# A change to a kernel

A Trainium2 kernel in raw Bass. Each change is traced through the code before it is run; then its result is given, and at the end why.

## The inputs

From the reference program:

~~~python
D_MODEL = 1024
BATCH = 1
SEQ = 256
DEPTH = 2
EPS = 1e-6
GLA_HEADS = 4
GLA_DK = 128
GLA_DV = 256
GLA_GATE_RANK = 16
GLA_GATE_TAU = 16.0
GLA_CHUNK = 64
GLA_PROJ = GLA_HEADS * (2 * GLA_DK + 2 * GLA_DV) + GLA_GATE_RANK
SWA_HEADS = 16
SWA_KV_HEADS = 4
SWA_GROUP = SWA_HEADS // SWA_KV_HEADS
SWA_HEAD_DIM = 64
SWA_WINDOW = 128
SWA_BLOCK = 128
ROT_DIM = SWA_HEAD_DIM // 4
ROPE_THETA = 500000.0
PEER_HEADS = 8
PEER_N_KEYS = 128
PEER_EXPERTS = PEER_N_KEYS * PEER_N_KEYS
PEER_TOPK = 16
PEER_QDIM = 256
PEER_BLOCK = 128
DEPTH_2 = 1
RET_HEADS = 4
RET_DK = 256
RET_DV = 256
RET_CHUNK = 128
MLA_HEADS = 8
MLA_NOPE = 128
MLA_ROPE = 64
MLA_V = 128
MLA_Q_LORA = 384
MLA_KV_LORA = 256
ATTN_BLOCK = 128
ROPE_THETA_2 = 10000.0
N_GROUPS = 4
EXPERTS_PER_GROUP = 8
TOP_K = 2
D_EXPERT = 256
RET_QK_W = RET_HEADS * RET_DK
RET_V_W = RET_HEADS * RET_DV
MLA_V_W = MLA_HEADS * MLA_V
IN_W = sum(SPLITS)
_drawn_inputs = setup_inputs
def setup_inputs(seed=0):
    out = dict(first_inputs(seed))
    for name, value in second_inputs(seed + 1).items():
        if name != "x":
            out[name + "_2"] = value
    return out
def setup_inputs(seed=0):
    import zlib
    import numpy as np
    out = dict(_drawn_inputs(seed))
    spreads = {}
    factors = {'norm_g': 3.077,
     'gla_b_g2': 3.75,
     'gla_norm_g': 5.56,
     'kv_mod_b': 4.792,
     'kv_norm_g': 8.0,
     'swa_sinks': 6.986,
     'norm1_2': 7.397,
     'norm2_2': 4.484,
     'q_norm_2': 8.0,
     'kv_norm_2': 8.0,
     'b_grp_2': 8.0,
     'b_exp_2': 6.089,
     'final_norm_2': 2.844}
    for name, (base, spread) in spreads.items():
        noise = np.random.default_rng([zlib.crc32(name.encode()), seed]).standard_normal(out[name].shape)
        drawn = base * np.exp(spread * noise) if base else spread * noise
        out[name] = __import__('jax').numpy.asarray(drawn.astype(out[name].dtype))
    for name, factor in factors.items():
        out[name] = (out[name] * factor).astype(out[name].dtype)
    return out
~~~

## The kernel

This version passes the check below. Parts that the changes do not touch are left out, as marked.

~~~python
from contextlib import ExitStack
import numpy as np
import concourse.bass as bass
from concourse import mybir
F32 = mybir.dt.float32
F32R = mybir.dt.float32r
I32 = mybir.dt.int32
U32 = mybir.dt.uint32
ALU = mybir.AluOpType
ACT = mybir.ActivationFunctionType
AX = mybir.AxisListType
P = 128
D = 1024
T = 256
DC = D // P
TT = T // P
# ... lines 17 to 20 left out
SH, SKV, SHD = 16, 4, 64
PH, NK, TOPK = 8, 128, 16
# ... lines 23 to 26 left out
NE = NG * EG
HG = 4
NEG = -1.0e30
# ... lines 30 to 40 stand in the diff
V_FIRST = 16
N_V = NK
V_ROWS = 3 * NK // 2
# ... lines 44 to 49 left out
MODS_DOWN = ((56, 88), (104, 136))
MODS_UP = (((40, 56), (88, 104)), ((136, 152),))
UP_ROWS = 16
UP_FROM = tuple(NK - 2 * UP_ROWS * len(segs) for segs in MODS_UP)
UP_DONE = tuple(UP_ROWS * sum(len(segs) for segs in MODS_UP[:l]) for l in range(3))
MODS_MOE = (152, 160)
BLOCKS = TT * 2
STEPS = NE + BLOCKS - 1
# ... lines 58 to 60 left out
SPLIT = [(name, k) for name, first, last in
# ... lines 62 to 75 left out
N_SLOTS = sum(n for _, n in STREAM)
# ... lines 77 to 85 left out
def offsets(table):
    at, out = 0, {}
# ... lines 88 to 109 left out
def shape_constants():
# ... lines 111 to 115 left out
    c["iota"] = np.tile(r, (P, 1))
# ... lines 117 to 154 left out
        for jb, lo in ((0, 0), (1, P)):
# ... lines 156 to 158 left out
    c["slots"] = np.tile(np.arange(BLOCKS * P), (P, 1))
# ... lines 160 to 163 left out
def block_program(nc, stream, vecs, xin, pos, wg2, subk, consts, consts_g, consts_s, consts2, consts_e, out):
    ctx = ExitStack()
    with ctx:
        def sb(name, shape, dt=F32):
            return ctx.enter_context(nc.sbuf_tensor(name, shape, dt))
        ring_all = sb("ring", [P, RING, CH])
        ring = [ring_all[:, i, :] for i in range(RING)]
        xT = sb("xT", [P, DC, T])
        hT = sb("hT", [P, DC, T])
        modv = sb("modv", [P, 160])
# ... lines 174 to 180 left out
        rs = sb("rs", [P, T])
        mean = sb("mean", [P, 4, T])
        route = mean[:, 0:3, :]
# ... lines 184 to 192 stand in the diff
        ARENA = NK * T
        N_LOADS = 5
        ROUTE_TILE = 56
        arena_at = nc.sbuf_base
        arena = sb("arena", [P, ARENA])
        def rounded(name, at, n):
            return nc.alloc_sbuf_tensor_at(name, [P, n], F32R, offset=arena_at + 4 * at)[:, :]
        bank = [ctx.enter_context(nc.psum_tensor(f"bank{i}", [P, 512], F32)) for i in range(8)]
        root = bank[6][:, T:2 * T]
        def V(name):
            return vec[:, VO[name][0]:VO[name][1]]
        def C(name):
            return cst[:, CO[name][0]:CO[name][1]]
        ident, ones, iota = C("ident"), C("ones"), C("iota")
        one_col = C("cols")[:, 4:5]
# ... lines 208 to 219 left out
        def sem(name):
            if name not in sems:
                sems[name] = ctx.enter_context(nc.semaphore(name))
            return sems[name]
        counts = {}
        def signal(name):
            counts[name] = counts.get(name, 0) + 1
            return sem(name)
        def signalled(name):
            return counts[name]
# ... lines 230 to 239 left out
        def head_rows(h, heads):
            per = heads // DC
# ... lines 242 to 245 left out
        ring_free = sem("ring_free")
        up_landed = [sem(f"up_landed{i}") for i in range(2)]
# ... lines 248 to 305 left out
        W = arena[:, 0:NK * T].rearrange("p (i t) -> p i t", i=NK)
# ... lines 307 to 365 left out
        E.upto, E.before = rope_c[:, 0:NE], rope_c[:, NE:2 * NE]
# ... lines 367 to 371 left out
        E.row = rope_s[:, 180:180 + STEPS]
        E.steps = rs[:, 0:5 * 36].bitcast(I32).rearrange("p (r s) -> p r s", r=5)
        UP_ROW, DOWN_ROW, BLOCK_NO, SLOT_AT, GATE_AT = range(5)
        E.slots = mean[:, 1:4, :].rearrange("p a t -> p (a t)")[:, CEO["slots"][0]:CEO["slots"][1]]
# ... lines 376 to 378 left out
        E.first = rounded("e_first", 18 * CH, CH).rearrange("p (a s) -> p a s", a=2)
        E.sort = rounded("e_sort", 19 * CH, CH).rearrange("p (a s) -> p a s", a=2)
        E.back = a_parts[:, :, :, :].rearrange("p x a t -> p (x a) t")
# ... lines 382 to 409 left out
        def v_used(sp, n, c, it=0):
# ... lines 411 to 426 left out
        def mod_parts(seg):
            if seg == MODS_GLA:
                return [arena[:, 2 * CH + i * P:2 * CH + (i + 1) * P] for i in range(24)]
            if seg == MODS_MOE:
                return [arena[:, ARENA - 3 * CH + i * P:ARENA - 3 * CH + (i + 1) * P] for i in range(8)]
            return [hT[:, 4 + i, 0:P] for i in range(4)]
        def first_buffer(i):
            return arena[:, 5 * CH + (i % 2) * CH:5 * CH + (i % 2 + 1) * CH]
        def first_part(i):
            return arena[:, 7 * CH + i * P:7 * CH + (i + 1) * P]
# ... lines 437 to 443 stand in the diff
            def slots(it, lo, hi):
                for k in range(lo, hi):
                    s = (at + k) % RING
                    sp.wait_ge(ring_free, it * RING + (at + k + 1))
                    sp.dma_start(ring[s][:, :], stream[it * RING + (main_row(at) + k)]).then_inc(landed[s], 16)
# ... lines 449 to 468 stand in the diff
                if RING <= i < RING + FIRST_MODS:
                    m = i - RING
                    if m in DIRECT_MODS:
                        sp.wait_ge(sem("first_direct"), DIRECT_MODS.index(m) + 1)
                    else:
                        sp.wait_ge(sem("first_product"), SUMMED_MODS.index(m) + 1)
# ... lines 475 to 477 left out
            def loads(first, last):
                whole = (last - first) // RING
                row = main_row(first)
                with sp.Fori(0, whole) as r:
                    for s in range(RING):
                        slot_ = (first + s) % RING
# ... lines 484 to 487 left out
            def mod_load(seg, m):
                j = mod_number(m)
                if m >= seg[0] + 2:
                    sp.wait_ge(sem("mod_made"), j - 1)
                sp.dma_start(mod_buffers(seg)[j % 2], stream[mod_row(m)]).then_inc(mod_landed[j % 2], 16)
            def loads_with_mods(first, last, seg, m, at):
                for i in range(first, last):
                    load(i)
                    for _ in range(at.count(i)):
                        mod_load(seg, m)
                        m += 1
                return m
# ... lines 500 to 514 stand in the diff
                for c in range(V_FIRST, V_FIRST + DRING):
                    if c % DRING < DRING - RING:
                        sp.wait_ge(sem(f"{n}_gated"), RING * (c % DRING + 1))
                    else:
                        v_used(sp, n, c - DRING)
                    v_load(c)
# ... lines 521 to 537 left out
            at = [8, 10, 14, gla + 1] + [gla + 2 + 3 * i // 2 for i in range(14)] + [gla + 27] * 6
# ... lines 539 to 570 left out
            row = step_row(UP_ROW, 1)
            for u in (2, 3):
                up_load(u, bass.ds(row, 4))
            row = step_row(UP_ROW, 2)
# ... lines 575 to 579 left out
            for p in range(3, STEPS):
                row = step_row(UP_ROW, p)
# ... lines 582 to 584 left out
                row = step_row(DOWN_ROW, p - 1)
# ... lines 586 to 589 left out
            row = step_row(DOWN_ROW, STEPS - 1)
# ... lines 591 to 817 left out
        def peer_pe(pe, l):
# ... lines 819 to 822 left out
            for a in range(TT):
                for h in range(PH):
# ... lines 825 to 829 left out
                    for half in range(2):
                        mm = pe.matmul(t[:, half * NK:(half + 1) * NK], R.q[:, 2 * h + half, a * P:(a + 1) * P],
                                       R.subk[:, half, :], start=True, stop=True)
# ... lines 833 to 835 left out
            up_pe(pe, l, 0, ROUTE_TILE)
            pe.wait_ge(sem(f"{n}_picked"), TT)
            for a in range(TT):
# ... lines 839 to 881 stand in the diff
                        w = w_parts[half % HALVES]
                        for q in range(4):
                            ws = slice(q * P, (q + 1) * P)
                            for i, (wp, hp) in enumerate(((0, 0), (0, 1), (1, 0))):
                                mm = pe.matmul(bank[k][:, 0:T], w[:, wp, ws], h_parts[:, hp, 4 * j + q, :],
                                               start=(j == 0 and q == 0 and i == 0),
                                               stop=(j == 1 and q == 3 and i == 2))
                                if j == 0 and q == 0 and i == 0:
                                    mm.then_inc(ring_free, 1)
                        mm.then_inc(sem(f"{n}_half_free"), 1)
                    if rows is not None and k % 2:
                        i = k // 2
                        pe.wait_ge(sem("up_made"), it * 2 + (UP_DONE[l] + UP_ROWS * rows + i + 1))
                        column(pe, bank[7][:, bass.ds(it * 2 + (UP_ROWS * rows + i), 1)], up_part(i)).then_inc(sem("up_column"), 1)
# ... lines 896 to 901 stand in the diff
                          start=False, stop=False, skip_group_check=True)
            with pe.Fori(0, NK // 16) as it:
                for k in range(16):
                    for e in range(2):
                        half = 2 * k + e
                        pe.wait_ge(sem(f"{n}_low"), it * 32 + (2 * NK + half + 1))
# ... lines 908 to 940 left out
        def attention_pe(pe, n, heads, vcols, vtok):
            def turned(h):
# ... lines 943 to 961 left out
        def swa_pe(pe):
# ... lines 963 to 981 left out
            def scores(h, t):
                c, rows = h // 2, slice((h % 2) * SHD, (h % 2 + 1) * SHD)
# ... lines 984 to 1345 left out
        def peer_act(act, l):
            n = f"p{l}"
            evict_split(act, evictions(act, f"peer{l}_q", f"{n}_q", lambda j: R.q[:, j, :], 16))
            base = MO[f"peer{l}_u"][0]
            def high(i_k, count, landing, table):
                slot_ = (table + i_k) % RING
                act.wait_ge(landed[slot_], landing)
                for j in range(2):
                    half = 2 * i_k + j
# ... lines 1355 to 1363 stand in the diff
                for h in range(PH):
                    copy_act(act, R.s[:, a, 2 * h:2 * h + 2, :], f"{n}_s{a}{h}",
                             lambda t: t[:, 0:2 * NK].rearrange("p (g n) -> p g n", g=2))
# ... lines 1367 to 1400 stand in the diff
                for j in range(2):
                    half = 2 * k + j
                    act.wait_ge(sem(f"{n}_parts_free"), it * 32 + (half + 1))
# ... lines 1404 to 1410 stand in the diff
                               ACT.Copy).then_inc(sem(f"{n}_ahigh"), 1)
            for k in range(16):
                down_high(k)
            with act.Fori(0, NK // 16 - 1) as it:
# ... lines 1415 to 1435 left out
        def attention_copies_act(act, n, heads, split):
            def out(h):
                act.wait_ge(full_sem(f"{n}_o{h}"), filled(f"{n}_o{h}"))
                rows, c = head_rows(h, heads)
# ... lines 1440 to 1463 left out
        def mix_act(act):
# ... lines 1465 to 1486 left out
            at = work.index(next(of for of in work if of[0] == ("gate_r", 0)))
            first, second = work[at][1], work[at + 1][1]
# ... lines 1489 to 1533 left out
            def high(u):
                act.wait_ge(sem(f"v_landed{u % RAWS}"), V_LANDED[0] + 16 * (u // RAWS + 1))
                if u >= PARTED:
                    act.wait_ge(sem("e_half"), u - PARTED + 1)
                for s in (slice(0, 2), slice(2, 4)):
                    act.activation(E.hl[u % PARTED][:, 0, s, :], E.raw[:, u % RAWS, s, :], ACT.Copy).then_inc(sem("e_high"), 1)
# ... lines 1540 to 1635 left out
            dve.tensor_tensor(t, r, r, ALU.mult).then_inc(signal("dve_step"), 1)
            dve.wait_ge(sem("dve_step"), signalled("dve_step"))
            dve.scalar_tensor_tensor(t, t, -0.5, m, ALU.mult, ALU.mult).then_inc(signal("dve_step"), 1)
            dve.wait_ge(sem("dve_step"), signalled("dve_step"))
            dve.scalar_tensor_tensor(r if out is None else out, t, 1.5, r, ALU.add, ALU.mult).then_inc(signal("dve_step"), 1)
            dve.wait_ge(sem("dve_step"), signalled("dve_step"))
# ... lines 1642 to 1654 left out
            dve.tensor_scalar(w, mean[:, 0, :], EPS, None, ALU.mult).then_inc(signal("dve_step"), 1)
            dve.wait_ge(sem("dve_step"), signalled("dve_step"))
# ... lines 1657 to 1664 left out
            dve.wait_ge(sem("dve_step"), signalled("dve_step"))
# ... lines 1666 to 1670 left out
                dve.tensor_copy(h_parts[:, 0, cs, :], src[:, cs, :]).then_inc(signal("dve_step"), 1)
                dve.wait_ge(sem("dve_step"), signalled("dve_step"))
# ... lines 1673 to 1677 left out
            dve.tensor_copy(h_parts[:, 0, 0:4, :], A.o[:, 0:4, :]).then_inc(signal("dve_step"), 1)
            dve.wait_ge(sem("dve_step"), signalled("dve_step"))
# ... lines 1680 to 1705 left out
                dve.tensor_scalar(tmp, r, lim, step, op, ALU.mult).then_inc(signal("dve_step"), 1)
                dve.wait_ge(sem("dve_step"), signalled("dve_step"))
                dve.tensor_tensor(r, r, tmp, ALU.add).then_inc(signal("dve_step"), 1)
                dve.wait_ge(sem("dve_step"), signalled("dve_step"))
            dve.tensor_scalar(r, r, PI_IN, -PI_IN, ALU.min, ALU.max).then_inc(signal("dve_step"), 1)
            dve.wait_ge(sem("dve_step"), signalled("dve_step"))
# ... lines 1712 to 1726 left out
                    dve.tensor_tensor(buf[:, 0:w], buf[:, 0:w], buf[:, w:2 * w], ALU.add).then_inc(signal("dve_step"), 1)
                    dve.wait_ge(sem("dve_step"), signalled("dve_step"))
# ... lines 1729 to 1732 left out
            dve.tensor_tensor(modv[:, 0:FIRST_MODS], t[:, 0:FIRST_MODS], V("mod_b")[:, 0:FIRST_MODS], ALU.add).then_inc(free_sem("mod"), 1)
# ... lines 1734 to 1738 left out
            dve.tensor_tensor(modv[:, at], tile_of(f"mods{g}")[:, 0:8], V("mod_b")[:, at], ALU.add).then_inc(free_sem(f"mods{g}"), 1)
# ... lines 1740 to 1744 left out
            dve.tensor_copy(ang, posi).then_inc(signal("dve_step"), 1)
            dve.wait_ge(sem("dve_step"), signalled("dve_step"))
            dve.tensor_scalar(ang, ang, inv, None, ALU.mult).then_inc(signal("dve_step"), 1)
            dve.wait_ge(sem("dve_step"), signalled("dve_step"))
            dve.tensor_scalar(k.bitcast(I32), ang, 1.0 / TWO_PI, None, ALU.mult).then_inc(signal("dve_step"), 1)
            dve.wait_ge(sem("dve_step"), signalled("dve_step"))
            dve.tensor_copy(kf, k.bitcast(I32)).then_inc(signal("dve_step"), 1)
            dve.wait_ge(sem("dve_step"), signalled("dve_step"))
            for c in (C1, C2, C3):
                dve.scalar_tensor_tensor(ang, kf, -c, ang, ALU.mult, ALU.add).then_inc(signal("dve_step"), 1)
                dve.wait_ge(sem("dve_step"), signalled("dve_step"))
            wrap(dve, ang, kf)
            dve.tensor_scalar(rope_s[:, :], ang, 1.0, None, ALU.mult).then_inc(signal("dve_step"), 1)
            dve.wait_ge(sem("dve_step"), signalled("dve_step"))
            dve.tensor_scalar(rope_c[:, :], ang, TWO_PI / 4, None, ALU.add).then_inc(signal("dve_step"), 1)
            dve.wait_ge(sem("dve_step"), signalled("dve_step"))
# ... lines 1761 to 1763 left out
            dve.tensor_scalar(rope_s[:, :], rope_s[:, :], sign, None, ALU.mult).then_inc(signal("dve_step"), 1)
            dve.wait_ge(sem("dve_step"), signalled("dve_step"))
        def gains_dve(dve, which):
            for i, g, at in which:
                dve.scalar_tensor_tensor(gain[:, i, :], modv[:, at:at + 8], 1.0, V(g), ALU.add, ALU.mult).then_inc(signal("dve_step"), 1)
            dve.wait_ge(sem("dve_step"), signalled("dve_step"))
        def exp_dve(dve, dst, x, tmp, tmp2):
            k = tmp.bitcast(I32)
            dve.tensor_scalar(k, x, 1.0 / LN2, None, ALU.mult).then_inc(signal("dve_step"), 1)
            dve.wait_ge(sem("dve_step"), signalled("dve_step"))
            dve.tensor_copy(tmp2, k).then_inc(signal("dve_step"), 1)
            dve.wait_ge(sem("dve_step"), signalled("dve_step"))
            dve.scalar_tensor_tensor(x, tmp2, -LN2_HI, x, ALU.mult, ALU.add).then_inc(signal("dve_step"), 1)
            dve.wait_ge(sem("dve_step"), signalled("dve_step"))
            dve.scalar_tensor_tensor(x, tmp2, -LN2_LO, x, ALU.mult, ALU.add).then_inc(signal("dve_step"), 1)
            dve.wait_ge(sem("dve_step"), signalled("dve_step"))
            dve.tensor_scalar(k, tmp2, 127.0, None, ALU.add).then_inc(signal("dve_step"), 1)
            dve.wait_ge(sem("dve_step"), signalled("dve_step"))
# ... lines 1782 to 1793 left out
        def gla_dve(dve):
# ... lines 1795 to 1838 left out
            for n in range(NCH - 1):
                for h in range(GH):
# ... lines 1841 to 1845 left out
                    else:
                        ins = dve.scalar_tensor_tensor(new, G.st[:, h, n % 2, :], G.dec[:, h, n:n + 1], t[:, 0:GDV],
# ... lines 1848 to 1852 left out
            for h in range(GH):
                dve.wait_ge(sem("g_sq"), h + 1)
                ins = dve.tensor_tensor(G.o[:, 2 * h:2 * h + 2, :], bank[4 + h][:, :].rearrange("p (e t) -> p e t", e=2),
# ... lines 1856 to 1874 left out
                    dve.tensor_tensor(G.o[:, 2 * h:2 * h + 2, :], G.o[:, 2 * h:2 * h + 2, :],
                                      r[:, h % 2:h % 2 + 1, :].broadcast_to([P, 2, T]), ALU.mult).then_inc(signal("g_y"), 1)
            for g in (3, 4):
# ... lines 1878 to 1910 stand in the diff
            values_p = bank[7][:, TOPK:TOPK + 256].rearrange("p (g k) -> p g k", g=16)
            parts_dve(dve, n, f"{l}b")
            for j in range(2, 16):
                split_lows(dve, f"peer{l}_q", j)
            dve.tensor_copy(iota16, iota[:, 0:TOPK]).then_inc(signal("dve_step"), 1)
            dve.wait_ge(sem("dve_step"), signalled("dve_step"))
            for a in range(TT):
# ... lines 1918 to 2008 left out
                dve.tensor_tensor(w3, w3,
                                            R.sum[:, 8:16].unsqueeze(2).broadcast_to([P, PH, TOPK]), ALU.mult).then_inc(signal(f"{n}_picked"), 1)
                dve.wait_ge(sem(f"{n}_picked"), signalled(f"{n}_picked"))
            for a in range(TT):
                dve.wait_ge(sem("turned"), TT * l + a + 1)
# ... lines 2014 to 2057 stand in the diff
                    dve.wait_ge(sem(f"{n}_high"), it * 32 + (2 * NK + half + 1))
                    w = d_parts[half % DHALVES]
                    dve.tensor_tensor(w[:, 1, :], v_slot(l, k)[:, j * 512:(j + 1) * 512],
                                      w[:, 0, :].bitcast(F32), ALU.subtract).then_inc(sem(f"{n}_low"), 1)
                dve.wait_ge(sem(f"{n}_ahigh"), it * 16 + (k + 1))
                dve.tensor_tensor(a_parts[:, k % 2, 1, :], W[:, bass.ds(it * 16 + k, 1), :].rearrange("p i t -> p (i t)"),
                                  a_parts[:, k % 2, 0, :].bitcast(F32), ALU.subtract).then_inc(sem(f"{n}_gated"), 1)
# ... lines 2065 to 2072 left out
            lo, hi = MODS_DOWN[l]
# ... lines 2074 to 2261 left out
        def moe_dve(dve):
# ... lines 2263 to 2301 left out
            def step(ins):
                ins.then_inc(signal("dve_step"), 1)
                dve.wait_ge(sem("dve_step"), signalled("dve_step"))
# ... lines 2305 to 2372 left out
            def low(u):
                for i, s in enumerate((slice(0, 2), slice(2, 4))):
                    dve.wait_ge(sem("e_high"), 2 * u + i + 1)
                    ins = dve.tensor_tensor(E.hl[u % PARTED][:, 1, s, :], E.raw[:, u % RAWS, s, :],
                                            E.hl[u % PARTED][:, 0, s, :].bitcast(F32), ALU.subtract)
                ins.then_inc(sem("e_low"), 1)
            def hidden(p):
                at = dve.value_load(E.steps[0:1, GATE_AT, p:p + 1], min_val=0, max_val=BLOCKS * NE - 1)
# ... lines 2381 to 2406 left out
            def y_low(c):
                cs = slice(c * P, (c + 1) * P)
                dve.wait_ge(sem("e_yhigh"), c + 1)
                dve.tensor_tensor(E.yp[1][:, :, cs], E.y[:, :, cs], E.yp[0][:, :, cs].bitcast(F32), ALU.subtract).then_inc(sem("e_ylow"), 1)
# ... lines 2411 to 2413 left out
            for c in range(DC):
                if c + 3 < DC:
                    y_low(c + 3)
# ... lines 2417 to 2442 stand in the diff
            c2_b = cact[:, 8:16].unsqueeze(2).broadcast_to([P, DC, P])
            for lo, hi, c in ((0, 2, c_b), (2, 8, c2_b if l else c_b)):
                with pool.Fori(0, hi - lo) as it:
                    for i in range(4):
                        j = j0 + 4 * lo + i
                        mod_pool(pool, seg, i, j, c, it)
        def moe_pool(pool):
            for a in range(TT):
                for h in range(2):
                    tile, ds = f"e_xt{a}{h}", slice(h * 512, (h + 1) * 512)
# ... lines 2453 to 2455 left out
            for u in range(2):
                for i, s in enumerate((slice(0, 2), slice(2, 4))):
                    pool.wait_ge(sem("e_high"), 2 * u + i + 1)
                    ins = pool.tensor_tensor(E.hl[u][:, 1, s, :], E.raw[:, u, s, :], E.hl[u][:, 0, s, :].bitcast(F32), ALU.subtract)
# ... lines 2460 to 2465 left out
            for p in range(1, STEPS):
                at = pool.value_load(E.steps[0:1, SLOT_AT, p:p + 1], min_val=0, max_val=(BLOCKS - 1) * P)
# ... lines 2468 to 2475 left out
        def mod_pool(pool, seg, i, j, c_b, it=None):
            buf, part = mod_buffers(seg)[j % 2], mod_parts(seg)[i % len(mod_parts(seg))]
            b3 = buf.rearrange("p (k n) -> p k n", k=DC)
            step = lambda k: 3 * j + k if it is None else it * 12 + (3 * j + k)
# ... lines 2480 to 2623 left out
~~~

## The check

Each version is built for the chip and then run in the instruction-level simulator with its race detector on. The run must end, and the outputs must be finite and agree with the reference within bounds. A version can fail by a data race, a semaphore race, a deadlock, NaN or inf, wrong values, a read of memory that it has not written, or a refusal by the build. The simulator fills memory that was never written with NaN and refuses most reads of bytes that still belong to an earlier tile. The race detector takes semaphore waits and drains, with what follows from them, as order. Queue order serves between TensorE's matmuls and transposes, except in the row-tile case below; on another engine it does not order a compute instruction's write after an earlier compute instruction's read, whatever the distance. It also counts as data races, when nothing orders them, two engines on one PSUM bank and 32-partition quadrant, reads included; two matmuls from different row tiles of one tiling mode into one bank and quadrant; and two Pool instructions in which different Q7 cores both read or both write the same 16 partitions, the cores being counted from each operand's start partition. A wait on an engine's compute instruction covers its earlier compute instructions. Most reads of SBUF or PSUM bytes last written under another tensor's name are refused, padding included.

## Change 1, to the kernel above

~~~diff
--- before.py
+++ after.py
@@ -30,11 +30,9 @@
 LOW = -3.0e38
 RING = 4
 HALVES = 4
-TURN = 16
-GROUPS = TURN // 4
-SCALED_G = (0, 2)
-PICKED_G = (1, 3)
-RELU_G = 3
+GROUP = 4
+GROUPS = T // GROUP
+TABLE_TILE = NK - GROUPS
 CH = 1024
 DHALVES = 8
 DRING = 8
@@ -184,9 +182,9 @@
         h_parts = sb("h_parts", [P, 2, DC, T], F32R)
         w_all = sb("w_parts", [P, HALVES, 2, CH // 2], F32R)
         w_parts = [w_all[:, i, :, :] for i in range(HALVES)]
-        hot1 = hT[:, :, :].rearrange("p s (k n) -> p (s k) n", k=2)
-        hot2 = h_parts[:, 0, :, :].rearrange("p s (k n) -> p (s k) n", k=2)
         a_parts = sb("a_parts", [P, 2, 2, T], F32R)
+        hot1 = hT[:, 4:8, :].rearrange("p s (k n) -> p (s k) n", k=2)
+        hot2 = a_parts[:, :, :, :].rearrange("p x a t -> p (x a t)").rearrange("p (s n) -> p s n", n=P)
         spare = h_parts[:, :, :, :].rearrange("p a c t -> p (a c t)")
         d_parts = [w_parts[i][:, :, :] for i in range(HALVES)]
         d_parts += [spare[:, i * CH:(i + 1) * CH].rearrange("p (a n) -> p a n", a=2) for i in range(DHALVES - HALVES)]
@@ -437,7 +435,7 @@
         def mod_number(m):
             return m - FIRST_MODS - sum(hi - lo for segs in MODS_UP for lo, hi in segs if m >= hi)
         def up_buffer(i):
-            return hT[:, 4 * i:4 * i + 4, :].rearrange("p c t -> p (c t)")
+            return hT[:, 2 * i:2 * i + 2, :].rearrange("p c t -> p (c t)")
         def up_part(i):
             return rs[:, i * P:(i + 1) * P]
         def up_loads(sp, l):
@@ -449,20 +447,21 @@
             for n, (lo, hi) in enumerate(MODS_UP[l]):
                 at = MO[f"peer{l}_u"][0] + UP_FROM[l] + 2 * UP_ROWS * n
                 row, done = mod_row(lo), UP_DONE[l] + UP_ROWS * n
-                for i in range(2):
-                    if n == 0:
-                        sp.wait_ge(ring_free, at - RING)
-                    if done:
-                        sp.wait_ge(sem("up_made"), done - 1 + i)
-                    sp.dma_start(up_buffer(i), stream[row + 3 * i]).then_inc(up_landed[i], 16)
                 if n == 0:
                     slots(-1, 0, RING)
+                for k in range(4):
+                    r, i = k // 2, k % 2
+                    slots(0, k, k + 1)
+                    if done + r:
+                        sp.wait_ge(sem("up_made" if i else "up_half"), done + r)
+                    sp.dma_start(up_buffer(i), stream[row + 3 * r, :, i * 512:(i + 1) * 512]).then_inc(up_landed[i], 16)
                 with sp.Fori(0, UP_ROWS // 2 - 1) as it:
-                    for i in range(2):
-                        slots(it, 2 * i, 2 * i + 2)
-                        sp.wait_ge(sem("up_made"), it * 2 + (done + i + 1))
-                        sp.dma_start(up_buffer(i), stream[it * 6 + (row + 3 * (i + 2))]).then_inc(up_landed[i], 16)
-                slots(UP_ROWS // 2 - 1, 0, RING)
+                    for k in range(4):
+                        r, i = k // 2, k % 2
+                        slots(it, RING + k, RING + k + 1)
+                        sp.wait_ge(sem("up_made" if i else "up_half"), it * 2 + (done + 2 + r))
+                        sp.dma_start(up_buffer(i), stream[it * 6 + (row + 3 * (2 + r)), :, i * 512:(i + 1) * 512])\
+                          .then_inc(up_landed[i], 16)
         @block.sync
         def _(sp):
             def load(i, row=None):
@@ -500,15 +499,15 @@
             def v_loads(l):
                 n, base, seg = f"p{l}", SO[f"peer{l}_v"][0], MODS_DOWN[l]
                 j0, row0 = mod_number(seg[0]), mod_row(seg[0])
-                def v_load(c):
+                def v_load(c, row=True):
                     sp.dma_start(v_slot(l, c), stream[base + 3 * (c // 2) + c % 2]).then_inc(v_landed(c), 16)
-                    if c % 4 == 3:
+                    if row and c % 4 == 3:
                         mod_load(seg, seg[0] + c // 4)
                 for c in range(RING):
                     sp.wait_ge(sem(f"{n}_low"), 2 * (NK - RING + c + 1))
-                    if c == RING - 1:
-                        sp.wait_ge(sem(f"{n}_table_free"), GROUPS + T // 4)
-                    v_load(c)
+                    v_load(c, False)
+                sp.wait_ge(sem(f"{n}_applied"), GROUPS + 2)
+                mod_load(seg, seg[0])
                 for c in range(RING, V_FIRST):
                     v_used(sp, n, c - RING)
                     v_load(c)
@@ -839,43 +838,35 @@
                 for k in range(3):
                     mm = pe.transpose(bank[4 + a][:, k * P:(k + 1) * P], R.pick[:, a, k, :], ident)
                 mm.then_inc(sem("turned"), 1)
-            if UP_FROM[l] > ROUTE_TILE:
-                up_pe(pe, l, ROUTE_TILE, UP_FROM[l])
+            up_pe(pe, l, ROUTE_TILE, TABLE_TILE)
             if l == 0:
                 pe.sem_inc(sem("up_column"), 2)
-            for i in range(len(MODS_UP[l])):
-                first = UP_FROM[l] + 2 * UP_ROWS * i
-                up_pe(pe, l, first, first + 2 * UP_ROWS, rows=i)
-            pe.sem_inc(sem(f"{n}_hot_free"), GROUPS)
-            pe.sem_inc(sem(f"{n}_table_free"), GROUPS)
-            pe.sem_inc(sem(f"{n}_parts_free"), HALVES)
-            with pe.Fori(0, T // TURN) as it:
-                for k in range(GROUPS):
-                    pe.wait_ge(sem(f"{n}_table_free"), it * GROUPS + (k + 1))
-                    if k == RELU_G:
-                        pe.wait_ge(sem(f"{n}_relu_hot2"), it + 1)
-                    else:
-                        pe.wait_ge(sem(f"{n}_hot2"), it * (GROUPS - 1) + (k + 1))
-                    if k in PICKED_G:
-                        pe.wait_ge(sem(f"{n}_picked_hot"), it * len(PICKED_G) + (PICKED_G.index(k) + 1))
-                    else:
-                        pe.wait_ge(sem(f"{n}_scaled_hot"), it * len(SCALED_G) + (SCALED_G.index(k) + 1))
-                    for s in range(4 * k, 4 * k + 4):
-                        mm = pe.matmul(bank[4 + k][:, (s % 4) * P:(s % 4 + 1) * P], hot2[:, s, :].bitcast(F32),
-                                       hot1[:, s, :], start=True, stop=True)
-                    mm.then_inc(sem(f"{n}_hot_free"), 1)
-            pe.wait_ge(sem(f"{n}_table_free"), GROUPS + T // 4)
-            pe.wait_ge(sem(f"{n}_hot_free"), GROUPS + T // 4)
-            pe.sem_inc(sem(f"{n}_parts_free"), DHALVES - HALVES)
-            pe.wait_ge(sem(f"{n}_gelu"), NK)
+            pe.sem_inc(sem(f"{n}_tabled"), 2)
+            for half in range(2):
+                first = TABLE_TILE + NK // 4 * half
+                up_pe(pe, l, first, first + NK // 4, rows=(first - UP_FROM[l]) // (2 * UP_ROWS) if first >= UP_FROM[l] else None,
+                      tables=GROUPS // 2 * half)
+            pe.sem_inc(sem(f"{n}_parts_free"), DHALVES)
+            pe.wait_ge(sem(f"{n}_applied"), GROUPS + 2)
             down_pe(pe, l)
             pe.wait_ge(sem("mods"), l + 1)
             act_y, dve_y = sem(f"{n}_ysb"), sem(f"{n}_ysb_dve")
             back_pe(pe, n, "kv" if l == 0 else "mid", {0: ((act_y, 1), (dve_y, 1)), 2: ((act_y, 2), (dve_y, 2))})
-        def up_pe(pe, l, first, last, rows=None):
+        def table_pe(pe, n, it, k, first):
+            pe.wait_ge(sem(f"{n}_hots"), it * 4 + (first + k + 1))
+            pe.wait_ge(sem(f"{n}_applied"), it * 4 + (first + k + 1))
+            for s in range(GROUP):
+                slot_ = GROUP * (k % 2) + s
+                mm = pe.matmul(bank[4 + k % 2][:, s * P:(s + 1) * P], hot2[:, slot_, :].bitcast(F32), hot1[:, slot_, :],
+                               start=True, stop=True)
+            mm.then_inc(sem(f"{n}_tabled"), 1)
+        def up_pe(pe, l, first, last, rows=None, tables=None):
             n = f"p{l}"
             with pe.Fori(0, (last - first) // 4) as it:
                 for k in range(4):
+                    if tables is not None:
+                        table_pe(pe, n, it, k, tables)
+                        pe.wait_ge(sem(f"{n}_gated_tile"), it * 4 + (tables + k + 1))
                     for j in range(2):
                         half = 2 * k + j
                         pe.wait_ge(sem(f"{n}_low"), it * 8 + (2 * first + half + 1))
@@ -896,6 +887,8 @@
         def down_pe(pe, l):
             n = f"p{l}"
             for b in range(4, 8):
+                if b == 7:
+                    pe.wait_ge(sem("up_rows"), l + 1)
                 pe.matmul(bank[b][:, 0:384], C("cols")[0:1, 5:6].broadcast_to([1, P]), cst[0:1, 0:384],
                           start=True, stop=False, skip_group_check=True)
                 pe.matmul(bank[b][:, 384:512], C("cols")[0:1, 5:6].broadcast_to([1, P]), cst[0:1, 0:P],
@@ -1355,9 +1348,9 @@
                     act.wait_ge(sem(f"{n}_half_free"), count + (j + 1))
                     act.activation(w_parts[half % HALVES][:, 0, :], ring[slot_][:, j * 512:(j + 1) * 512],
                                    ACT.Copy).then_inc(sem(f"{n}_high"), 1)
-            def gelu(i, k, count):
+            def gelu(i, k, count, out=None):
                 act.wait_ge(sem(f"{n}_half_free"), HALVES + count)
-                act.activation(W[:, i, :], bank[k][:, 0:T], ACT.Gelu).then_inc(sem(f"{n}_gelu"), 1)
+                act.activation(W[:, i, :] if out is None else out, bank[k][:, 0:T], ACT.Gelu).then_inc(sem(f"{n}_gelu"), 1)
             def tile_at(i):
                 return 16 * ((base + i) // RING + 1)
             for a in range(TT):
@@ -1367,34 +1360,26 @@
                     if a == TT - 1 and h in (2, 5):
                         high(h // 3, 2 * (h // 3), tile_at(h // 3), base)
             high(2, 4, tile_at(2), base)
-            for first, last in ((0, ROUTE_TILE), (ROUTE_TILE, NK - 8)):
-                if first:
-                    act.wait_ge(sem(f"{n}_picked"), TT)
-                with act.Fori(first // 8, last // 8) as it:
-                    for k in range(8):
-                        gelu(bass.ds(it * 8 + k, 1), k % 4, it * 16 + 2 * (k + 1))
-                        high((k + 3) % 8, it * 16 + 2 * (k + 3), it * 32 + tile_at(k + 3), base)
+            with act.Fori(0, ROUTE_TILE // 8) as it:
+                for k in range(8):
+                    gelu(bass.ds(it * 8 + k, 1), k % 4, it * 16 + 2 * (k + 1))
+                    high((k + 3) % 8, it * 16 + 2 * (k + 3), it * 32 + tile_at(k + 3), base)
+            act.wait_ge(sem(f"{n}_picked"), TT)
+            for i in range(ROUTE_TILE, TABLE_TILE):
+                gelu(slice(i, i + 1), i % 4, 2 * (i + 1))
+                high((i + 3) % 8, 2 * (i + 3), tile_at(i + 3), base)
+                if i == ROUTE_TILE:
+                    act.wait_ge(sem("turned"), TT * (l + 1))
+                at = TABLE_TILE + 4 * (i - ROUTE_TILE)
+                act.activation(W[:, at:at + 4, :], W[:, 0:4, :], ACT.Copy, scale=0.0, bias=1.0).then_inc(sem(f"{n}_ones"), 1)
+            with act.Fori(TABLE_TILE // 8, NK // 8 - 1) as it:
+                for k in range(8):
+                    gelu(None, k % 4, it * 16 + 2 * (k + 1), bank[k % 4][:, 0:T])
+                    high((k + 3) % 8, it * 16 + 2 * (k + 3), it * 32 + tile_at(k + 3), base)
             for i in range(NK - 8, NK):
-                gelu(slice(i, i + 1), i % 4, 2 * (i + 1))
+                gelu(None, i % 4, 2 * (i + 1), bank[i % 4][:, 0:T])
                 if i + 3 < NK:
                     high((i + 3) % 8, 2 * (i + 3), tile_at(i + 3), base)
-            act.wait_ge(sem("negated"), l + 1)
-            for it in range(T // TURN):
-                for i, k in enumerate(SCALED_G):
-                    act.wait_ge(sem(f"{n}_diff"), it * GROUPS + (k + 1))
-                    part = hot1[:, 4 * k:4 * k + 4, :]
-                    act.activation(part, part, ACT.Abs).then_inc(sem(f"{n}_abs"), 1)
-                    act.wait_ge(sem(f"{n}_abs"), it * len(SCALED_G) + (i + 1))
-                    for s in range(4 * k, 4 * k + 4):
-                        tok = slice(it * TURN + s, it * TURN + s + 1)
-                        ins = act.activation(hot1[:, s, :], hot1[:, s, :], ACT.Relu, scale=mean[:, 3, tok],
-                                             bias=route[:, 2, tok])
-                    ins.then_inc(sem(f"{n}_scaled_hot"), 1)
-                act.wait_ge(sem(f"{n}_diff2"), it + 1)
-                part = hot2[:, 4 * RELU_G:4 * RELU_G + 4, :]
-                act.activation(part, part.bitcast(F32), ACT.Abs).then_inc(sem(f"{n}_abs2"), 1)
-                act.wait_ge(sem(f"{n}_abs2"), it + 1)
-                act.activation(part, part.bitcast(F32), ACT.Relu, scale=-1.0, bias=one_col).then_inc(sem(f"{n}_relu_hot2"), 1)
             def down_high(k, it=0):
                 c = k
                 act.wait_ge(v_landed(c), it * 32 + v_landed_at(l, c))
@@ -1404,7 +1389,9 @@
                     act.activation(d_parts[half % DHALVES][:, 0, :], v_slot(l, c)[:, j * 512:(j + 1) * 512],
                                    ACT.Copy).then_inc(sem(f"{n}_high"), 1)
                 if k == 0:
-                    act.wait_ge(sem(f"{n}_table_free"), GROUPS + T // 4)
+                    act.wait_ge(sem(f"{n}_applied"), GROUPS + 2)
+                if k == 1:
+                    act.wait_ge(sem(f"{n}_gated_tile"), GROUPS + 4)
                 if k >= 2:
                     act.wait_ge(sem(f"{n}_parts_free"), it * 32 + (DHALVES + 2 * (k - 1)))
                 act.activation(a_parts[:, k % 2, 0, :], W[:, bass.ds(it * 16 + k, 1), :].rearrange("p i t -> p (i t)"),
@@ -1878,33 +1865,32 @@
                 mods_dve(dve, g)
             gains_dve(dve, ((1, "ng0b", 32),))
             update_dve(dve, "g_out", mod(16))
-        def up_mods_dve(dve, l):
-            sums = [bank[6][:, i * P:(i + 1) * P] for i in range(2)]
+        def up_row_dve(dve, l, row, done, j, it=0):
             c = cact[:, 8 * l:8 * l + 8]
-            steps = 2 * (DC - 1)
-            for n in range(len(MODS_UP[l])):
-                done = UP_DONE[l] + UP_ROWS * n
-                with dve.Fori(0, UP_ROWS // 2) as it:
-                    for k in range(DC):
-                        for i in range(2):
-                            w = up_buffer(i)[:, k * P:(k + 1) * P]
-                            if k == 0:
-                                dve.wait_ge(up_landed[i], it * 16 + (done * 8 + 16))
-                                dve.tensor_scalar(sums[i], w, c[:, 0:1], None, ALU.mult).then_inc(sem("up_step"), 1)
-                                continue
-                            dve.wait_ge(sem("up_step"), it * steps + (done // 2 * steps + 2 * k - 1 + i))
-                            if k < DC - 1:
-                                dve.scalar_tensor_tensor(sums[i], w, c[:, k:k + 1], sums[i], ALU.mult, ALU.add)\
-                                   .then_inc(sem("up_step"), 1)
-                            else:
-                                dve.wait_ge(sem("up_column"), it * 2 + (done + i + 1))
-                                dve.scalar_tensor_tensor(up_part(i), w, c[:, k:k + 1], sums[i], ALU.mult, ALU.add)\
-                                   .then_inc(sem("up_made"), 1)
+            r = row % 2
+            total = bank[6][:, r * P:(r + 1) * P]
+            at = lambda n, per: it * (2 * per) + ((done + row) * per + n)
+            w = up_buffer(j // 4)[:, j % 4 * P:(j % 4 + 1) * P]
+            if j % 4 == 0:
+                dve.wait_ge(up_landed[j // 4], at(16, 16))
+            if j == 0:
+                dve.tensor_scalar(total, w, c[:, 0:1], None, ALU.mult).then_inc(sem("up_step"), 1)
+                return
+            if j == 4:
+                dve.wait_ge(sem("up_half"), at(1, 1))
+            else:
+                dve.wait_ge(sem("up_step"), at(j if j < 4 else j - 1, 6))
+            if j == 7:
+                dve.wait_ge(sem("up_column"), at(1, 1))
+            out = up_part(r) if j == 7 else total
+            dve.scalar_tensor_tensor(out, w, c[:, j:j + 1], total, ALU.mult, ALU.add)\
+               .then_inc(sem({3: "up_half", 7: "up_made"}.get(j, "up_step")), 1)
+        def up_rows_dve(dve, l):
             dve.wait_ge(sem("up_column"), UP_DONE[l + 1] + 2)
             for n, (lo, hi) in enumerate(MODS_UP[l]):
-                dve.tensor_tensor(modv[:, lo:hi], bank[7][:, UP_ROWS * n:UP_ROWS * (n + 1)], V("mod_b")[:, lo:hi], ALU.add)\
-                   .then_inc(signal("dve_step"), 1)
-            dve.wait_ge(sem("dve_step"), signalled("dve_step"))
+                ins = dve.tensor_tensor(modv[:, lo:hi], bank[7][:, UP_ROWS * n:UP_ROWS * (n + 1)], V("mod_b")[:, lo:hi], ALU.add)
+            ins.then_inc(sem("up_rows"), 1)
+            dve.wait_ge(sem("up_rows"), l + 1)
         def peer_dve(dve, l):
             n = f"p{l}"
             iota16 = bank[7][:, 0:TOPK]
@@ -2014,44 +2000,59 @@
                 dve.tensor_copy(route[:, :, a * P:(a + 1) * P],
                                 bank[4 + a][:, 0:384].rearrange("p (k t) -> p k t", k=3)).then_inc(sem(f"{n}_route"), 1)
             dve.wait_ge(sem(f"{n}_route"), TT)
-            dve.tensor_scalar(mean[:, 3, :], route[:, 2, :], -1.0, None, ALU.mult).then_inc(sem("negated"), 1)
-            up_mods_dve(dve, l)
-            dve.wait_ge(sem(f"{n}_gelu"), NK)
-            def apply_tables(it, k):
-                dve.wait_ge(sem(f"{n}_hot_free"), it * GROUPS + (GROUPS + k + 1))
-                part = W[:, :, bass.ds(it * TURN + 4 * k, 4)]
-                dve.tensor_tensor(part, part, bank[4 + k][:, :].rearrange("p (t i) -> p i t", t=4),
-                                  ALU.mult).then_inc(sem(f"{n}_table_free"), 1)
-            iota_p, gates_p = bank[0][:, 0:P], bank[0][:, P:P + T]
-            dve.tensor_copy(iota_p, iota)
-            dve.tensor_copy(gates_p, route[:, 2, :]).then_inc(signal("dve_step"), 1)
-            dve.wait_ge(sem("dve_step"), signalled("dve_step"))
-            def ones2(it, k):
-                dve.wait_ge(sem(f"{n}_hot_free"), it * GROUPS + (k + 1))
-                dve.tensor_tensor(hot2[:, 4 * k:4 * k + 4, :], iota_p.unsqueeze(1).broadcast_to([P, 4, P]),
-                                  route[:, 1, bass.ds(it * TURN + 4 * k, 4)].unsqueeze(2).broadcast_to([P, 4, P]),
-                                  ALU.is_equal).then_inc(sem(f"{n}_hot2"), 1)
-            def picked(it, k):
-                dve.wait_ge(sem(f"{n}_diff"), it * GROUPS + (k + 1))
-                part = hot1[:, 4 * k:4 * k + 4, :]
-                dve.scalar_tensor_tensor(part, part, 0.0, gates_p[:, bass.ds(it * TURN + 4 * k, 4)].unsqueeze(2)
-                                         .broadcast_to([P, 4, P]), ALU.is_equal, ALU.mult).then_inc(sem(f"{n}_picked_hot"), 1)
-            for k in range(GROUPS):
-                if k != RELU_G:
-                    ones2(0, k)
-            picked(0, 1)
-            with dve.Fori(0, T // TURN - 1) as it:
-                for k in range(GROUPS):
-                    apply_tables(it, k)
-                    if k != RELU_G:
-                        ones2(it + 1, k)
-                    if k == 0:
-                        picked(it, 3)
-                picked(it + 1, 1)
-            for k in range(GROUPS):
-                apply_tables(T // TURN - 1, k)
-                if k == 0:
-                    picked(T // TURN - 1, 3)
+            iota_p = bank[6][:, T:T + P]
+            dve.tensor_copy(iota_p, iota).then_inc(signal("dve_step"), 1)
+            dve.memset(W[:, TABLE_TILE + NK // 4:NK, :], 1.0).then_inc(signal("dve_step"), 1)
+            dve.wait_ge(sem("dve_step"), signalled("dve_step"))
+            dve.sem_inc(sem(f"{n}_applied"), 2)
+            dve.sem_inc(sem(f"{n}_gated_tile"), 4)
+            def row_step(first, it, k, j):
+                if first >= UP_FROM[l] - TABLE_TILE:
+                    i = (first + TABLE_TILE - UP_FROM[l]) // (2 * UP_ROWS)
+                    up_row_dve(dve, l, k // 2, UP_DONE[l] + UP_ROWS * i, 4 * (k % 2) + j, it)
+            def make_hots(first, it, k, tokens):
+                at = it * 16 + GROUP * (first + k)
+                if tokens[0] == 0:
+                    dve.wait_ge(sem(f"{n}_tabled"), it * 4 + (first + k + 1))
+                for s in tokens:
+                    dve.tensor_scalar(hot1[:, GROUP * (k % 2) + s, :], iota_p, route[:, 0, bass.ds(at + s, 1)],
+                                      route[:, 2, bass.ds(at + s, 1)], ALU.is_equal, ALU.mult)
+                    row_step(first, it, k, s)
+            def finish_hots(first, it, k):
+                at = it * 16 + GROUP * (first + k)
+                dve.tensor_tensor(hot2[:, GROUP * (k % 2):GROUP * (k % 2 + 1), :], iota_p.unsqueeze(1).broadcast_to([P, GROUP, P]),
+                                  route[:, 1, bass.ds(at, GROUP)].unsqueeze(2).broadcast_to([P, GROUP, P]), ALU.is_equal)                   .then_inc(sem(f"{n}_hots"), 1)
+            def apply_table(first, it, k):
+                dve.wait_ge(sem(f"{n}_tabled"), it * 4 + (first + k + 3))
+                dve.wait_ge(sem(f"{n}_gated_tile"), it * 4 + (first + k + 3))
+                part = W[:, :, bass.ds(it * 16 + GROUP * (first + k), GROUP)]
+                dve.tensor_tensor(part, part, bank[4 + k % 2][:, :].rearrange("p (t i) -> p i t", t=GROUP), ALU.mult)\
+                   .then_inc(sem(f"{n}_applied"), 1)
+            def gate_tile(first, it, k, last=0):
+                dve.wait_ge(sem(f"{n}_applied"), it * 4 + (first + k + 4 - last))
+                dve.wait_ge(sem(f"{n}_gelu"), it * 4 + (TABLE_TILE + first + k + 1))
+                part = W[:, bass.ds(it * 4 + (TABLE_TILE + first + k), 1), :].rearrange("p i t -> p (i t)")
+                dve.tensor_tensor(part, part, bank[k % 4][:, 0:T], ALU.mult).then_inc(sem(f"{n}_gated_tile"), 1)
+            def step(first, it, k, skip=False):
+                make_hots(first, it, k, (0, 1))
+                if not skip or k >= 1:
+                    apply_table(first, it, k - 1)
+                make_hots(first, it, k, (2, 3))
+                finish_hots(first, it, k)
+                if not skip or k >= 2:
+                    gate_tile(first, it, k - 2)
+            dve.wait_ge(sem(f"{n}_ones"), TABLE_TILE - ROUTE_TILE)
+            for k in range(4):
+                step(0, 0, k, True)
+            for first, turns in ((4, GROUPS // 8 - 1), (GROUPS // 2, GROUPS // 8)):
+                back = 1 if first == 4 else 0
+                with dve.Fori(back, turns + back) as it:
+                    for k in range(4):
+                        step(first - 4 * back, it, k)
+            apply_table(GROUPS, 0, -1)
+            gate_tile(GROUPS, 0, -2)
+            gate_tile(GROUPS, 0, -1, 1)
+            up_rows_dve(dve, l)
             def down_low(k, it=0):
                 for j in range(2):
                     half = 2 * k + j
@@ -2417,26 +2418,17 @@
                 update_dve(dve, "e_y", mod(112 + 40), (c,))
         def peer_pool(pool, l):
             n, base = f"p{l}", MO[f"peer{l}_u"][0]
+            def lows(it, k):
+                for j in range(2):
+                    half = 2 * k + j
+                    pool.wait_ge(sem(f"{n}_high"), it * 8 + (half + 1))
+                    w = w_parts[half % HALVES]
+                    pool.tensor_tensor(w[:, 1, :], ring[(base + k) % RING][:, j * 512:(j + 1) * 512],
+                                       w[:, 0, :].bitcast(F32), ALU.subtract).then_inc(sem(f"{n}_low"), 1)
             with pool.Fori(0, NK // 4) as it:
                 for k in range(4):
-                    for j in range(2):
-                        half = 2 * k + j
-                        pool.wait_ge(sem(f"{n}_high"), it * 8 + (half + 1))
-                        w = w_parts[half % HALVES]
-                        pool.tensor_tensor(w[:, 1, :], ring[(base + k) % RING][:, j * 512:(j + 1) * 512],
-                                           w[:, 0, :].bitcast(F32), ALU.subtract).then_inc(sem(f"{n}_low"), 1)
-            pool.wait_ge(sem(f"{n}_route"), TT)
-            with pool.Fori(0, T // TURN) as it:
-                for k in range(GROUPS):
-                    pool.wait_ge(sem(f"{n}_hot_free"), it * GROUPS + (k + 1))
-                    pool.tensor_tensor(hot1[:, 4 * k:4 * k + 4, :], iota.unsqueeze(1).broadcast_to([P, 4, P]),
-                                       route[:, 0, bass.ds(it * TURN + 4 * k, 4)].unsqueeze(2).broadcast_to([P, 4, P]),
-                                       ALU.subtract).then_inc(sem(f"{n}_diff"), 1)
-                pool.wait_ge(sem(f"{n}_gelu"), NK)
-                pool.tensor_tensor(hot2[:, 4 * RELU_G:4 * RELU_G + 4, :], iota.unsqueeze(1).broadcast_to([P, 4, P]),
-                                   route[:, 1, bass.ds(it * TURN + 4 * RELU_G, 4)].unsqueeze(2).broadcast_to([P, 4, P]),
-                                   ALU.subtract).then_inc(sem(f"{n}_diff2"), 1)
-            pool.wait_ge(sem(f"{n}_hot_free"), GROUPS + T // 4)
+                    lows(it, k)
+            pool.wait_ge(sem(f"{n}_applied"), GROUPS + 2)
             seg = MODS_DOWN[l]
             first, j0 = (0, 2)[l], mod_number(seg[0])
             c_b = cact[:, 0:8].unsqueeze(2).broadcast_to([P, DC, P])
~~~

### Trace

1. Hunks in order.
- Constants: GROUP=4, GROUPS=T/4=64, TABLE_TILE=128-64=64. TURN, SCALED_G, PICKED_G and RELU_G go.
- Buffers: hot1 becomes hT[4:8], viewed [P,8,128]. hot2 becomes a_parts, viewed [P,8,128]. up_buffer(i) is hT[2i:2i+2], 512 floats.
- up_loads: a mod row arrives as two halves, gated by `up_half` and `up_made`; ring slots are interleaved.
- v_loads: the first mod load is pulled out behind `applied`.
- PE: table matmuls (banks 4, 5) are interleaved with up tiles 64..127; `tabled`, `hots`, `applied`, `gated_tile` are new.
- ACT: `ones` copies into W[64:96]; Gelu in place in banks 0..3 for tiles 64 and up; hot scaling removed.
- DVE: row steps, hot vectors, table application, gating and `up_rows`.
- Pool: only lows, then mods.

2. Buffer overlap. hT holds 8 chunks of 256: up buffers take chunks 0..3 and hot1 takes 4..7, which are disjoint. hot2 needs 8*128=1024 floats and a_parts has 2*2*256=1024. h_parts is still read by up matmuls, and neither hot view touches it now.

3. Ring loads. Are items lost or doubled? Old code for a segment with n=0: slots(-1), seven trips, slots(7), hence groups -1..7. New: slots(-1,0,4), then slots(0,k,k+1) for k=0..3, then trips it=0..6 of `slots(it, RING + k, RING + k + 1)`, groups 1..7. The set is the same; the slot number (at+4+k)%4 and row it*4+main+4+k agree. For n=1 the groups are 0..7 in both.

4. Mod halves. For row R, half 0 waits `up_half` >= R and half 1 `up_made` >= R. Trip 0, r=0 gives done+2; trip 6, r=1 gives done+15, the last row. `up_half` is attached to j=3, the last reader of buffer 0; `up_made` to j=7, the last reader of buffer 1. `up_landed` expects 16*(done+row+1) per half, one DMA per row per buffer, with none in flight together.

5. up_row_dve counts. j=0,1,2,4,5,6 increment `up_step`: six per row. j=1..3 wait 1..3, j=4 waits `up_half`, j=5 waits 4, j=6 waits 5, j=7 waits 6. Each matches the increment just before it. Does j=0 overwrite a sum that j=7 of row R-2 may still read? Row R-1's j=1 waits on its own j=0, which follows that j=7 and so covers it. up_part(r) is rewritten after `up_column` >= R+1; with the initial 2, column R-2 is finished.

6. Layer offsets. UP_FROM=(64,96), UP_DONE=(0,32,48). Layer 0: first=0 gives i=0, first=32 gives i=1, done 16. Layer 1: first=0 fails `first >= 32`, first=32 gives i=0, done 32. PE rows are 0,1 for layer 0 and None,0 for layer 1. Eight trips times two rows make 16. These agree.

7. Table pipeline. Step s waits `tabled` >= s+1, so with 2 initial, table s-2 has released its hot slots. PE table s waits `hots` >= s+1 and `applied` >= s+1, so group s-2 has left bank 4+s%2. The Trainium skill's PSUM page makes a bank shared by two engines an error; here each bank's read and write are separated by these waits. Four start=True matmuls per bank use disjoint columns and never accumulate, so cleared bits do no harm.

8. DVE order on W. Step 5: apply(4) waits `gated_tile` >= 7; gates 0..2 give 4+3=7. gate(3) waits `applied` >= 7; applications 0..4 give 2+5=7. End: apply(63) waits 66, gates 0..61 give 66; gate(62) waits 66 and gate(63) waits 63+4-1=66, with `applied`=66. The gates of 62 and 63 write separate tiles. Negative k indexes correctly: -1%2=1 is bank 5, -2%4=2 and -1%4=3.

9. Loop coverage. Python steps 0..3, then Fori(1,8) with first=0 covers 4..31, then Fori(0,8) with first=32 covers 32..63. Token start 4*63=252, end 256.

10. Ones in W. ACT at i=56..63 writes W[64+4(i-56)], tiles 64..95; DVE memset fills 96..127. Do routing values still live there? ACT waits `picked` and `turned` first; DVE has copied route after `turned`. The copy reads W[0:4], finite Gelu values, and 0*x+1=1. Its same-engine dependence on gelu 0..3 passes through later half_free, low and high waits. DVE waits `ones`=8 before the first application, which also covers gelu 0..63. Every tile then receives table times Gelu, in either order.

11. In-place Gelu. gelu(t) waits half_free for all of tile t; gate waits `gelu` >= 64+idx+1; PE tile t waits `gated_tile` >= idx+1, meaning tile t-4 gated. For tiles 64..67 that wait is initial, but low(t) follows high(t), issued after gelu(t-4), so the banks are clear.

12. Could the chain close a cycle? ACT at high(t+3) needs item t+3, behind mod half t+2 (local), which needs DVE step t. That step needs only gelu(t-2) and table t-2. PE tile t needs gate t-4. The row-R column needs `up_made` from step 2R+1, which waits column R-2. All arrows go backward.

13. Removed waits. `parts_free` now rises by 8 at once on PE, with no completion wait. Can ACT overwrite h_parts (d_parts 4..7) under an up matmul? ACT has already run gelu(127), behind half_free 4+256, the final up matmul. Closed by `act.wait_ge(sem(f"{n}_half_free"), HALVES + count)`.

14. Handover to down. ACT k=0 writes a_parts after `applied`=66, so hot2 is free; from k=1 it has `gated_tile`=68, so tiles 64..127 are complete. PE touches banks 4..6 after 66, when iota_p (bank 6), row sums and tables have all been read; bank 7 waits `up_rows`. Pool's mod_parts in hT[4:8] and the sync mod load also wait 66. The mod products' PSUM bank is in lines left out; the first down matmul itself waits a DVE low issued after the last gates.

15. Operand legality. make_hots has one PSUM tensor and two fp32 [P,1] SBUF pointers. gate_tile and apply_table each have one PSUM input. iota_p is written in bank 6 and waited on. The pointer scalars sit at register offsets, and the old ACT scaling loop was unrolled with static ones; the Trainium skill does not say that a dynamic pointer is refused. The ScalarE page allows immediate scale and bias, which fits `scale=0.0, bias=1.0`.

16. Weighing. No fault is followed to failure. What remains open is acceptance of register-offset scalars (H), then an unseen user of a moved buffer (B). The riskiest new access is the d_parts write over h_parts, closed by the half_free wait before gelu(127). The forecast is that this version will pass.

Verdict before the run: it passes the check (chance of passing: 77 in 100).

### Result

The version deadlocked.

~~~text
DeadlockException: Deadlock detected!
simulate(): machine quiescent with 9 timeline(s) still parked — deadlock:
  Core 0: PE waits for DVE, DVE waits for ACT, ACT waits for PE.
  The program has branches, so an instruction said to be still to come may never run.
  Core 0: PE is stuck at I-4092 (EventSemaphore, just before kernel.py:860): p0_hots (Sem166) is 0 and must be >= 1. DVE I-17319 (TensorTensor, kernel.py:2023) would add 1, but comes 9 instructions after I-17306, where DVE is stuck; 11 more instructions would add to it.
  Core 0: DVE is stuck at I-17306 (EventSemaphore, just before kernel.py:2018): p0_ones (Sem218) is 7 and must be >= 8. ACT I-11700 (Activation, kernel.py:1374) would add 1, but comes 2 instructions after I-11697, where ACT is stuck.
  Core 0: ACT is stuck at I-11697 (Activation, kernel.py:1349): p0_half_free (Sem160) is 132 and must be >= 133. PE I-4114 (Matmult, kernel.py:877) would add 1, but comes 17 instructions after I-4092, where PE is stuck; 15 more instructions would add to it.
  Core 0: SP is stuck at I-296 (DMACopy, kernel.py:457): up_half (Sem120) is 0 and must be >= 1. DVE I-17318 (TensorScalarPtr, kernel.py:1886) would add 1, but comes 8 instructions after I-17306, where DVE is stuck; 7 more instructions would add to it.
  Core 0: PL is stuck at I-15285 
~~~

## Trying a fix

ACT, DVE and PE wait in a ring; the message is cut at PL. At i = 63, ACT has passed `gelu`, whose threshold is 4 + 128 = 132. The added loop then runs `high(66)` before its eighth `ones` copy; its first half needs 2 * 66 + 1 = 133, an increment from tile 64. PE now runs `table_pe` before that tile and wants `p0_hots` >= 1. DVE makes that only after `p0_ones` >= 8, and has 7. SP's `up_half` wait is a consequence of DVE's. Step 12 started its argument after this wait. A repair must publish all eight copies without needing tile 64. Placing each copy before `high(i + 3)` does so, while DVE's wait still covers gelu 0..63. The printed steady loop, `high(t + 3)` against step t + 1 - 64, closes no such ring.

~~~diff
--- before.py
+++ after.py
@@ -1368,9 +1368,9 @@
             for i in range(ROUTE_TILE, TABLE_TILE):
                 gelu(slice(i, i + 1), i % 4, 2 * (i + 1))
-                high((i + 3) % 8, 2 * (i + 3), tile_at(i + 3), base)
                 if i == ROUTE_TILE:
                     act.wait_ge(sem("turned"), TT * (l + 1))
                 at = TABLE_TILE + 4 * (i - ROUTE_TILE)
                 act.activation(W[:, at:at + 4, :], W[:, 0:4, :], ACT.Copy, scale=0.0, bias=1.0).then_inc(sem(f"{n}_ones"), 1)
+                high((i + 3) % 8, 2 * (i + 3), tile_at(i + 3), base)
             with act.Fori(TABLE_TILE // 8, NK // 8 - 1) as it:
                 for k in range(8):
~~~

The eighth `ones` now follows gelu(63), which needs only tile 63, so DVE can make the first hots, PE can run tile 64 and `high(66)` can proceed. The earlier `turned` wait is safe: gelu(56) already needs tile 56, which PE runs after the transposes. Counts and buffers stay unchanged. The main risk is a second fault in the table pipeline or in the handover to down, neither reached by the first run. Chance of passing: 77 in 100.

The patched version passed the check.

The run confirms that publishing the eighth copy ahead of `high(66)` ends the ring, and that no second fault shows to the check in the table pipeline or the handover to down; the patched version was not run on a chip. The patch cures the fault. It adds no wait and keeps the whole change; what it gives up is only that each `high(i + 3)` in this loop now queues behind one copy, and `high(59)` also behind the `turned` wait. The sentence "A repair must publish all eight copies without needing tile 64" was too strict. By the printed code, DVE's `ones` wait could instead stand in front of the first `apply_table`, since making hots 0 needs no copy; that version was not run.

## Why change 1 failed

The deciding rule is that a queue runs in program order, so an increment behind a parked wait cannot come, even when its own operands are ready.

Before the change, the up tiles waited on no table, and the one-hot work started only after the last up tile, so ACT's lookahead of three tiles met no DVE wait for a later ACT instruction. The tiles with `rows` did wait for `up_made`, which DVE made ahead of its wait for `gelu`. A chip hangs too: the debugging page names unsatisfiable semaphore waits as a cause, and each queue waits in program order.

The trace in hindsight. Step 12 went wrong. It asked whether the chain could close a cycle and answered "That step needs only gelu(t-2) and table t-2" and "All arrows go backward". It left out the `ones` wait in front of step 0, though step 10 had quoted its value: "DVE waits `ones`=8 before the first application". That wait in fact stands before all hot making, so it also gates `hots`. Step 12 also left out that PE tile t needs hots t, which step 7 had. Its "table t-2" is one short as well: `apply_table` in step t waits for table t-1, an arrow that still goes backward and closes no ring.

Step 12 also gave `high(t+3)` only its load dependence and not its `half_free` wait. With t=63, 2*66+1-4 = 129 halves, so `high(t+3)` needs the first half of tile t+1: an arrow forward of the ACT position. Step 12 argued the steady loop, with these links missing, and did not look at the entry into it. The patched version changes only the statement order at that entry.

To carry over. When a software pipeline gains a new stage, run the last trip before it and the first trip inside it across all engines: for each one-off wait at the entry, check that its last increment is not queued behind a lookahead that needs work of the new stage which that wait itself holds back.
